# A change to a kernel

A Trainium2 kernel in Tile. Each change is traced through the code before it is run; then its result is given, and at the end why.

## The inputs

From the reference program:

~~~python
D_MODEL = 1024
BATCH = 1
SEQ = 512
DEPTH = 2
CHUNK = 64
N_META = 16
N_HEADS_A = 8
HEAD_DIM = 64
D_A = N_HEADS_A * HEAD_DIM
N_IDX_HEADS = 8
IDX_DIM = HEAD_DIM
TOPK_MAX = 256
POOL_WINDOWS = (2, 4, 8, 16)
N_POOL_GROUPS = len(POOL_WINDOWS)
D_B = D_MODEL // 2
POOL_GROUP_DIM = D_B // N_POOL_GROUPS
Q_BLOCK = 128
ROPE_THETA = 10000.0
EPS = 1e-6
NEG_INF = -1e30
IN_WIDTHS = (D_A, HEAD_DIM, HEAD_DIM, D_A, D_B, D_B, N_IDX_HEADS * IDX_DIM, IDX_DIM, N_IDX_HEADS, 2 * D_MODEL)
D_IN = sum(IN_WIDTHS)
kernel_name = 'hybrid_dsa_pool_gated_block'
_drawn_inputs = setup_inputs
def setup_inputs(seed: int = 0) -> dict:
    key = jax.random.key(seed)
    ks = jax.random.split(key, 12)
    def nrm(k, shape, scale):
        return scale * jax.random.normal(k, shape, jnp.float32)
    return {
        'x': nrm(ks[0], (BATCH, SEQ, D_MODEL), 1.0),
        'meta_tokens': nrm(ks[1], (N_META, D_MODEL), 1.0),
        'norm_gain': 1.0 + nrm(ks[2], (DEPTH, D_MODEL), 0.05),
        'w_in': nrm(ks[3], (DEPTH, D_MODEL, D_IN), D_MODEL ** -0.5),
        'q_norm_gain': 1.0 + nrm(ks[4], (DEPTH, HEAD_DIM), 0.05),
        'k_norm_gain': 1.0 + nrm(ks[5], (DEPTH, HEAD_DIM), 0.05),
        'pool_w': nrm(ks[6], (DEPTH, N_POOL_GROUPS, POOL_GROUP_DIM, POOL_GROUP_DIM), POOL_GROUP_DIM ** -0.5),
        'pool_b': nrm(ks[7], (DEPTH, D_B), 0.02),
        'pool_scale': 1.0 + nrm(ks[8], (DEPTH, D_B), 0.1),
        'w_branch_a': nrm(ks[9], (DEPTH, D_A, D_MODEL), D_A ** -0.5),
        'w_branch_b': nrm(ks[10], (DEPTH, D_B, D_MODEL), D_B ** -0.5),
        'w_out': nrm(ks[11], (DEPTH, D_MODEL, D_MODEL), D_MODEL ** -0.5),
    }
def setup_inputs(seed=0):
    import zlib
    import numpy as np
    out = dict(_drawn_inputs(seed))
    spreads = {}
    factors = {'q_norm_gain': 8.0, 'k_norm_gain': 8.0, 'pool_b': 6.016}
    for name, (base, spread) in spreads.items():
        noise = np.random.default_rng([zlib.crc32(name.encode()), seed]).standard_normal(out[name].shape)
        drawn = base * np.exp(spread * noise) if base else spread * noise
        out[name] = jnp.asarray(drawn.astype(out[name].dtype))
    for name, factor in factors.items():
        out[name] = (out[name] * factor).astype(out[name].dtype)
    return out
~~~

## The kernel

This version passes the check below. Parts that the changes do not touch are left out, as marked.

~~~python
from collections import deque
from contextlib import ExitStack, nullcontext
import concourse.bass as bass
import concourse.tile as tile
from concourse import mybir
from concourse._compat import with_exitstack
F32 = mybir.dt.float32
F32R = mybir.dt.float32r
AF = mybir.ActivationFunctionType
OP = mybir.AluOpType
AX = mybir.AxisListType
D = 1024
KT = D // 128
T = 528
NM = 16
NH = 8
HD = 64
EPS = 1e-6
BIG = 1e30
TAKEN = -3e38
IDX_SCALE = (NH ** -0.5) * (HD ** -0.5)
TOK = [(0, 16), (16, 128), (144, 128), (272, 128), (400, 128)]
HB = 272
NCOL = 968
LB = 6
PB = 4
TB = 5
R_ATT = (1.95, 1.7)
FULL = 1.0
CAP = 1.5
W0 = 3
LAG0 = 2
LAG1 = 2
LAG2 = 3
LAG3 = 3
FI = 8
QN = 2
R_IDX = 3
UF = 2
LEAD = 5
NK = [144, 272, 400, 528]
KPARTS = [[(0, 144)], [(0, 272)], [(0, 400)], [(0, 272), (272, 256)]]
KV = 200
class Metered:
    def __init__(self, engine, cost):
        self.engine, self.cost, self.us = engine, cost, 0.0
    def __getattr__(self, name):
        fn = getattr(self.engine, name)
        def call(*a, **k):
            self.us += self.cost(name, *a)
            return fn(*a, **k)
        return call
def cols(ap):
    n = 1
    for d in ap.shape[1:]:
        n *= d
    return n
def pe_cost(name, out, a, b):
    if name == "transpose":
        return 0.082 if a.dtype == F32R else 0.107
    n = cols(b)
    if a.dtype == F32R:
        return max(n / 2167, 0.107)
    return 4 * n / 2400 / (2 if out.shape[0] <= 64 else 1)
def dve_cost(name, out, a=None, *rest):
    if name == "memset":
        return 0.1
    n = max(cols(out), cols(a))
    return 0.15 + n * (0.00052 if name in ("tensor_copy", "tensor_scalar") else 0.00104)
@with_exitstack
def tile_block(ctx: ExitStack, tc: tile.TileContext, x, meta, w_in, pool_w, w_a, w_b, w_out, rows, hgain, c_tab, out):
    nc = tc.nc
    act, gp = nc.scalar, nc.gpsimd
    pe, dve = Metered(nc.tensor, pe_cost), Metered(nc.vector, dve_cost)
    one = ctx.enter_context(tc.tile_pool(name="one", bufs=1))
    wpool = ctx.enter_context(tc.tile_pool(name="wpool", bufs=2))
    tmp = ctx.enter_context(tc.tile_pool(name="tmp", bufs=2))
    psum = ctx.enter_context(tc.tile_pool(name="psum", bufs=4, space=bass.MemoryType.PSUM))
    ctx.enter_context(tc.manual_schedule(engines={mybir.EngineType.PE, mybir.EngineType.DVE}))
    def f(ap):
        return ap.bitcast(F32)
    BANKS = {"d": 3, "a": 4, "v": 1}
    def bank(tag, dt=F32):
        return psum.tile([128, 512], dt, tag=tag, name=tag, bufs=BANKS[tag])
    def w_rows(w, c0, cols):
        return w.rearrange("(k p) e -> p k e", p=128)[:, :, c0:c0 + cols]
    chunks = []
    mixed, by_dma, plain, turned = set(), set(), set(), set()
    for l in range(2):
        wi = w_rows(w_in[l], 0, w_in.shape[2])
        turned |= {len(chunks) + i for i in (0, 2, 7, 10)}
        chunks.append([(wi[:, :, 2176:2432], 0)])
        plain.add(len(chunks))
        chunks.append([(wi[:, :, 512:640], 0), (wi[:, :, 2688:2816], 128)])
        mb = [3784, 4040, 4296, 4552]
        order = [2432, 1664, 1920, 1408, 1152, 0, 640, 896, 256]
        chunks += [[(wi[:, :, c:c + 256], 0)] for c in order]
        chunks += [[(w_rows(w_b[l], c, 512), 0)] for c in (0, 512)]
        by_dma |= set(range(len(chunks) - 10, len(chunks))) - turned
        mixed |= set(range(len(chunks), len(chunks) + 8))
        chunks += [[(wi[:, :, c:c + 256], 0)] for c in (*mb, 2760, 3016, 3272, 3528)]
        chunks += [[(w_rows(w_a[l], c, 512), 0)] for c in (0, 512)]
        chunks += [[(w_rows(w_out[l], c, 256), 0)] for c in (0, 256, 512, 768)]
    W = {"load": 0, "prep": 0, "use": 0}
    raws, ready = {}, {}
    def w_place():
        c = W["load"]
        W["load"] += 1
        kt = chunks[c][0][0].shape[1]
        raws[c] = [wpool.tile([128, kt // 2, 2048 // kt], F32, tag="raw", name="raw", bufs=4) for s in range(2)]
        return c
    def w_fetch(c, s):
        kt = chunks[c][0][0].shape[1]
        for src, o in chunks[c]:
            nc.sync.dma_start(raws[c][s][:, :, o:o + src.shape[2]], src[:, s * kt // 2:(s + 1) * kt // 2, :])
    def w_load():
        if W["load"] < len(chunks):
            c = w_place()
            for s in range(2):
                w_fetch(c, s)
    prep_q = deque()
    hold = [10 ** 6]
    popped = [0]
    progress = {}
    def prep_one():
        popped[0] += 1
        prep_q.popleft()()
    def w_tile():
        return wpool.tile([128, 1024], F32R, tag="w", name="w", bufs=8)
    def w_prep_enqueue(casts_first=False, after=None):
        c = W["prep"]
        if c >= len(chunks):
            return
        W["prep"] += 1
        kt = chunks[c][0][0].shape[1]
        cols = 2048 // kt
        if c in plain:
            return
        ready[c] = {}
        if c in mixed:
            prep_q.extend(mixed_prep(c))
            return
        parts = ready[c] = ([], [])
        def split(which):
            t = w_tile()
            if c in turned:
                parts[which].extend(t.rearrange("p (a k e) -> p k a e", a=2, k=4)[:, k] for k in range(4))
                return t.rearrange("p (a h d) -> p a h d", a=2, d=32)
            t = t.rearrange("p (k e) -> p k e", e=cols)
            parts[which].extend(t[:, k] for k in range(kt // 2))
            return t
        def raw_of(s):
            return raws[c][s].rearrange("p k (h a d) -> p a (k h) d", a=2, d=32) if c in turned else raws[c][s]
        his = {}
        def high(s):
            his[s] = split(0)
            act.copy(his[s], raw_of(s))
        def low(s):
            dve.tensor_sub(split(1), raw_of(s), f(his[s]))
            if s == 1:
                del raws[c]
                w_load()
        def second():
            low(0)
            high(1)
        def minus(s):
            t = split(1)
            act.activation(t, raws[c][s], AF.Copy, scale=-1.0)
            gp.dma_start(t, raws[c][s], accum_op=OP.add)
        def plus(s):
            t = split(0)
            act.copy(t, raws[c][s])
            if s == 1:
                del raws[c]
                w_load()
        def highs():
            with tc.issue_after(after) if after else nullcontext():
                high(0)
                high(1)
# ... lines 180 to 183 left out
        else:
            prep_q.extend((lambda: high(0), second, lambda: low(1)))
    def mixed_prep(c):
        r0, r1 = raws[c]
# ... lines 188 to 190 left out
        def hi(n):
            t = w_tile().rearrange("p (s k e) -> p s k e", s=2, k=4)
            ops[n] = t
            act.copy(t[:, 0], blk[src[n]])
        def lo(n):
            dve.tensor_sub(ops[n][:, 1], blk[src[n]], f(ops[n][:, 0]))
        def mix(eng, to, x, y, op):
            eng.tensor_tensor(blk[to], blk[x], blk[y], op=op)
        def i0():
            hi("a11")
        def i1():
            lo("a11")
            mix(dve, "a11", "a11", "a21", OP.subtract)
            hi("a12")
        def i2():
            lo("a12")
            blk["s2"] = tmp.tile([128, 544], F32, tag="L", name="s2", bufs=LB)[:, :512].rearrange(
                "p (k e) -> p k e", k=4)
            mix(dve, "s2", "a22", "a11", OP.subtract)
            mix(dve, "a21", "a21", "a22", OP.add)
        def i3():
            hi("s2")
        def i4():
            lo("s2")
            mix(dve, "a12", "a12", "s2", OP.subtract)
            hi("s1")
        def i5():
            lo("s1")
            hi("s3")
        def i6():
            lo("s3")
            hi("s4")
        def i7():
            lo("s4")
            hi("a22")
        def i8():
            lo("a22")
            del raws[c]
            w_load()
        def counted(fn):
            def item():
                fn()
                progress[c] += 1
            return item
        progress[c] = 0
        return [counted(fn) for fn in (i0, i1, i2, i3, i4, i5, i6, i7, i8)]
    def flush_prep():
        while prep_q:
            prep_one()
    def chunk(ahead=True):
        flush_prep()
        c = W["use"]
        W["use"] += 1
        if ahead:
            w_prep_enqueue()
        return ready.pop(c)
    pend = deque()
    fill = deque()
    count = [0]
    rate = [1]
    def later(fn, n=2):
        pend.append((count[0] + n, fn))
    def pump(n=1):
        for _ in range(n):
            while fill:
                try:
                    next(fill[0])
                    break
                except StopIteration:
                    fill.popleft()
# ... lines 261 to 263 left out
    def half_done():
        credit[0] += rate[0] / 2
        n = int(credit[0])
        credit[0] -= n
        pump(n)
    def group_done():
        count[0] += 1
        due = [p for p in pend if p[0] <= count[0]]
        for p in due:
            pend.remove(p)
        for p in due:
            p[1]()
        if prep_q and hold[0]:
            hold[0] -= 1
            prep_one()
        half_done()
        spare[0] += FULL * (pe.us - seen[0]) - (dve.us - seen[1])
        spare[0] = min(spare[0], CAP)
        seen[0], seen[1] = pe.us, dve.us
        while spare[0] > 0 and sel:
            before = dve.us
            try:
                next(sel[0])
            except StopIteration:
                sel.popleft()
            spare[0] -= dve.us - before
        seen[1] = dve.us
    def flush():
        while pend:
            pend.popleft()[1]()
    def drain():
        while fill:
            pump()
    consts = one.tile([128, NCOL], F32, name="consts")
    par = one.tile([32, 128], F32, name="par")
    start = one.tile([128, 2, D], F32, tag="D", name="start")
# ... lines 300 to 303 left out
    warm = one.tile([128, 1], F32, name="warm")
    ones = one.tile([128, 1], F32, name="ones")
    dve.memset(ones, 1.0)
    act.activation(warm, ones, AF.Exp)
    idle = tmp.tile([128, 544], F32R, tag="L", name="idle", bufs=LB)
    gp.memset(f(idle), 0.0)
    gp.tensor_copy(idle[:, :512], f(idle[:, :512]))
    def spin(n):
        ps = bank("d")
        for _ in range(n):
            pe.matmul(ps[:, :512], idle[:, :128], idle[:, :512], start=True, stop=True)
    spin(W0)
    gains = one.tile([128, 2, 64], F32, name="gains")
    gq = one.tile([128, 2, 2], F32, name="gq")
    xt = one.tile([128, 4, D], F32, tag="C", name="xt")
    dma = nc.sync.dma_start
    dma(xt[:, 0, :], x[0, 0:128, :])
    dma(xt[:, 1, :], x[0, 128:256, :])
    first, kv = w_place(), w_place()
    w_fetch(kv, 0)
    dma(consts[:, 128:], c_tab[:, 128:])
    dma(gains, bass.AP(tensor=hgain.tensor, offset=hgain.offset + 128, ap=[[0, 128], [64, 2], [1, 64]]))
    for h in range(4):
        dma(gq[32 * h:32 * h + 32].rearrange("p l a -> p (l a)"),
            bass.AP(tensor=hgain.tensor, offset=hgain.offset, ap=[[1, 32], [32, 4]]))
    w_fetch(kv, 1)
    for s in range(2):
        w_fetch(first, s)
    for t in range(2, 4):
        dma(xt[:, t, :], x[0, t * 128:(t + 1) * 128, :])
    ident = consts[:, 0:128]
    rect = consts[:, 128:192].rearrange("p (g c) -> p g c", g=4)
# ... lines 336 to 339 left out
    identr = one.tile([128, 128], F32R, name="identr")
    act.copy(identr, ident)
    mhalf = one.tile([128, 1], F32, name="mhalf")
    dve.memset(mhalf, -0.5)
    parT = one.tile([128, 32], F32, name="parT")
    psc = one.tile([128, 8], F32, name="psc")
    RES = [one.tile([128, KT, T], F32, tag="R", name="res")]
    dram = ctx.enter_context(tc.tile_pool(name="dram", bufs=1, space=bass.MemoryType.DRAM))
    KK = one.tile([128, 2, T], F32R, name="KK")
    KI = {}
    V = one.tile([128, 4, 64], F32, name="V")
    VM = one.tile([16, 64], F32, name="VM")
    wab = one.tile([128, 4, NH], F32, name="wab")
    wsg = one.tile([128, 4, NH], F32, name="wsg")
    CS = one.tile([128, 2, T], F32, name="CS")
    heads4 = one.tile([128, 4], F32, name="heads4")
    alt = one.tile([128, 1], F32, name="alt")
    BV = one.tile([128, 4, 2, 64], F32, name="BV")
    RQ = one.tile([128, 4, NH], F32, name="RQ")
    qm = one.tile([128, NH, 16], F32R, name="qm")
    rqm = one.tile([128, 1], F32, name="rqm")
    NR = one.tile([128, 4, NH], F32, name="NR")
    def small(n, name):
        return tmp.tile([128, n], F32, tag=f"sm{n}", name=name, bufs=6)
    def sheet(n, name):
        if n > HB:
            return tmp.tile([128, 544], F32, tag="L", name=name, bufs=LB)
        return tmp.tile([128, HB], F32, tag="tt", name=name, bufs=TB)
    def ptile(name, dt=F32):
        return tmp.tile([128, 512], dt, tag="P", name=name, bufs=PB)
    def turned_tables():
        dve.tensor_tensor(heads4, hmask[:, ::2], hmask[:, 1::2], op=OP.add)
        for h in range(4):
            gp.memset(alt[32 * h:32 * h + 32], 2.0 * (h % 2) - 1.0)
        for c, tab in enumerate((ctab, stab)):
            for ts_ in ((0, 1, 2), (3, 4)):
                tp = bank("a")
# ... lines 377 to 383 left out
    def inv_rms(o, i, eng=gp):
        half = mhalf[:o.shape[0], :1].to_broadcast(list(o.shape))
        if i is not None:
            eng.tensor_scalar(o, i, EPS, None, op0=OP.add)
        gp.tensor_tensor(o, o, half, op=OP.pow)
    hhi = one.tile([128, KT, T], F32R, name="hhi")
    hlo = one.tile([128, KT, T], F32R, name="hlo")
    H = hhi, hlo
    NF = [None]
    def norm_half(l, hf, rstd, lag=1, pool=(1, 3, 5, 7)):
# ... lines 394 to 398 left out
        if hf == 0:
            NF[0] = [one.tile([128, 4, T], F32, tag=tag, name="nf") for tag in ("Ahi", "Alo")]
        nf = [NF[0][k // 4][:, k % 4, a:a + n] for k in range(KT)]
        for k in range(KT + lag):
            if k < KT:
                t = nf[k]
                dve.scalar_tensor_tensor(t, RES[0][:, k, a:a + n], parT[:, l * 8 + k:l * 8 + k + 1], rb[:, :n],
# ... lines 406 to 411 left out
    def plain_mm(ps, t, k, raw):
        s, m = TOK[t]
        pe.matmul(ps[:m, :KV], NF[0][k // 4][:, k % 4, s:s + m], raw[k // 4][:, k % 4, :KV], start=k == 0,
                  stop=k == KT - 1)
    def plain_trio(raw, mid):
        pss = [bank("v"), bank("d"), bank("d")]
        for k in range(KT):
            for t in (1, 2):
                plain_mm(pss[t], t, k, raw)
        mid()
        for k in range(KT):
            plain_mm(pss[0], 0, k, raw)
        return pss
    def plain_group(t, raw):
        ps = bank("d")
        for k in range(KT):
            plain_mm(ps, t, k, raw)
            if k == 3:
                half_done()
        return ps
    def dense(w, mt_, a, n, rhs=H, kt=KT, late=False, turn=False):
        ps = bank("d")
        def part(wk):
            if turn:
                return wk[:, mt_]
            return wk[:, mt_ * 128:(mt_ + 1) * 128]
        steps = [(w[0], r, k) for k in range(kt) for r in rhs] + [(w[1], rhs[0], k) for k in range(kt)]
        if late:
            steps.sort(key=lambda e: e[1] is rhs[1])
        parts = max(n * kt // 1024, 1)
        for e, (ww, r, k) in enumerate(steps):
            pe.matmul(ps[:, :n], part(ww[k]), r[:, k, a:a + n], start=e == 0, stop=e == len(steps) - 1)
            if (e + 1) % (len(steps) // parts) == 0 and e + 1 < len(steps):
                (group_done if (e + 1) * 4 // len(steps) == 2 and parts == 4 else half_done)()
        return ps
    def kv_post(l, t, ps):
        s, m = TOK[t]
        p2 = ps[:m, :256].rearrange("p (g c) -> p g c", g=2)[:, :, 0:64]
        sq = tmp.tile([128, 64], F32, tag="tt", name="sq", bufs=TB)
# ... lines 451 to 454 left out
        t1 = tmp.tile([128, HB], F32, tag="tt", name="t1", bufs=TB)
        t2 = tmp.tile([128, HB], F32, tag="tt", name="t2", bufs=TB)
# ... lines 457 to 470 left out
            def meta_values():
                rp = bank("a")
                pe.matmul(rp[:, :64], repl, VM, start=True, stop=True)
                for h in range(NH):
                    dve.tensor_scalar(BV[:, h // 2, h % 2, :], rp[:, :64], hmask[:, h:h + 1], None, op0=OP.mult)
            later(meta_values, 3)
        gp.tensor_tensor(t1[:m, :128], t1[:m, :128], t2[:m, :128], op=OP.add)
        ks = ptile("ks", F32R)[:, :512].rearrange("p (j c) -> p j c", j=4)
        k4 = ks[:m].rearrange("p (g a) (b d) -> p g a b d", g=2, b=2)
        b1 = v1[:, :, None, :].to_broadcast([m, 2, 2, 64])
        def second():
            dve.tensor_scalar(t1[:m, :64], t1[:m, :64], rk[:m], None, op0=OP.mult)
            act.copy(k4[:, :, 0], b1)
        def third():
            dve.tensor_sub(k4[:, :, 1], b1, f(k4[:, :, 0]))
        def trans():
            tp = bank("a", F32R)
            for j in range(4):
                pe.transpose(tp[:, j * 128:j * 128 + m], ks[:m, j, :], identr[:m, :m])
            t4 = f(tp).rearrange("p (g j c) -> p g j c", g=2, j=2)
            act.copy(KK[:, :, s:s + m], t4[:, 0, :, :m])
            act.copy(KI[0][:, :, s:s + m], t4[:, 1, :, :m])
        later(second, 1)
        later(third, 2)
        later(trans, 4)
    def query_pair(l, g, hf, w, normed, dst, between=None):
        a, n = (HB, T - HB) if hf else (0, HB) if normed and l == 0 else (16, HB - 16)
        M, sq = [None, None], [None, None]
        via = dram.tile([128, 4, n], F32, name=f"via{l}{g}{hf}{int(normed)}")
        rows_of = via.rearrange("(s a d) h t -> s h d a t", s=2, a=2)
        def first(b, ps):
            m = M[b] = tmp.tile([128, 544], F32, tag="L", name="turned", bufs=LB)[:, :2 * n].rearrange(
                "p (c n) -> p c n", c=2)
            p2 = ps[:, None, :n].to_broadcast([128, 2, n])
            if normed:
                dve.scalar_tensor_tensor(m, p2, gq[:, l, b:b + 1], CS[:, :, a:a + n], op0=OP.mult, op1=OP.mult)
                sq[b] = tmp.tile([128, HB], F32, tag="tt", name="sq", bufs=TB)[:, :n]
                act.activation(sq[b], ps[:, :n], AF.Square, scale=HD ** -0.5)
            else:
                dve.tensor_tensor(m, p2, CS[:, :, a:a + n], op=OP.mult)
            if b:
                gp.tensor_tensor(M[0][:, 0], M[0][:, 0], m[:, 1], op=OP.subtract)
                gp.tensor_tensor(M[0][:, 1], M[0][:, 1], m[:, 0], op=OP.add)
        parts = []
        def part(name):
            if 2 * n > 512:
                return tmp.tile([128, 544], F32R, tag="L", name=name, bufs=LB)
            return ptile(name, F32R)
        def second():
            t = part("qhi")[:, :2 * n].rearrange("p (c n) -> p c n", c=2)
            parts.append(t)
            act.copy(t, M[0])
            if normed:
                dve.tensor_add(sq[0], sq[0], sq[1])
        def third():
            t = part("qlo")[:, :2 * n].rearrange("p (c n) -> p c n", c=2)
            for h in range(4):
                dma(rows_of[0, h], f(parts[0][32 * h:32 * h + 32]))
            dve.tensor_sub(t, M[0], f(parts[0]))
            parts.append(t)
            if normed:
                norms()
        def norms():
            sp = bank("a")
            for x_ in range(2):
                o = TOK[1 + 2 * hf + x_][0] - a
                pe.matmul(sp[:, 4 * x_:4 * x_ + 4], sq[0][:, o:o + 128], heads4, start=True, stop=True)
            r = RQ[:, 2 * hf:2 * hf + 2, 4 * g:4 * g + 4]
            dve.tensor_scalar(r, sp[:, :8].rearrange("p (t h) -> p t h", t=2), EPS, None, op0=OP.add)
            gp.tensor_tensor(r, r, mhalf[:, :, None].to_broadcast([128, 2, 4]), op=OP.pow)
            if a == 0:
                qm2 = tmp.tile([128, 4, 16], F32, tag="qm2", name="qm2", bufs=1)
                dve.tensor_tensor(qm2, heads4[:, :, None].to_broadcast([128, 4, 16]),
                                  sq[0][:, None, 0:16].to_broadcast([128, 4, 16]), op=OP.mult)
                def meta_norms():
                    sp = bank("a")
                    o = slice(64 * g, 64 * g + 64)
                    pe.matmul(sp[o, 0:1], qm2.rearrange("p h c -> p (h c)"), ones, start=True, stop=True)
                    dve.tensor_scalar(rqm[o], sp[o, 0:1], EPS, None, op0=OP.add)
                later(meta_norms, 1)
        def fourth():
            for h in range(4):
                dma(rows_of[1, h], f(parts[1][32 * h:32 * h + 32]))
        def fifth():
            todo = [(dst[x_], TOK[1 + 2 * hf + x_][0] - a, 128) for x_ in range(2)]
            if a == 0:
                todo.append((qm[:, 4 * g:4 * g + 4], 0, 16))
            for d, o, m in todo:
                gp.dma_start(d, via[:, :, o:o + m])
        for b in range(2):
            ps = dense(w, b, a, n, turn=True)
            later(lambda b=b, ps=ps: first(b, ps), 1)
            if b:
                for k, fn in enumerate((second, third, fourth, fifth)):
                    later(fn, 2 + k)
            if between:
                between(b)
            group_done()
    SC = {}
    def index_steps(i, g, qS):
        n = NK[i]
        for hh in range(4):
            h = 4 * g + hh
            r = tmp.tile([128, 544], F32, tag="L", name="r", bufs=LB)
            for o, w in KPARTS[i]:
                ps = bank("a")
                pe.matmul(ps[:, :w], qS[:, hh, :], KI[0][:, 0, o:o + w], start=True, stop=False)
                pe.matmul(ps[:, :w], qS[:, hh, :], KI[0][:, 1, o:o + w], start=False, stop=True)
                e = min(w, n - o)
                act.activation(r[:, n - 1::-1] if i == 0 else r[:, o:o + e], ps[:, :e], AF.Relu,
                               scale=wab[:, i, h:h + 1])
            later(lambda h=h, r=r: accumulate(i, h, r), 1)
            yield
    def accumulate(i, h, r):
        n = NK[i]
        if h == 0:
            SC[i] = tmp.tile([128, n], F32, tag=f"sc{i}", name=f"sc{i}", bufs=1)
            dve.tensor_scalar(SC[i], r[:, :n], wsg[:, i, 0:1], 0.0, op0=OP.mult, op1=OP.add)
        else:
            dve.scalar_tensor_tensor(SC[i], r[:, :n], wsg[:, i, h:h + 1], SC[i], op0=OP.mult, op1=OP.add)
        if h == NH - 1:
            if i == 0:
                dve.memset(SC[i][0:64, 0:64], BIG)
            else:
                dve.memset(SC[i][0:64, n - 64:n], -BIG)
            if i % 2:
                sel.append(topk_steps([i - 1, i]))
    def topk_steps(tiles):
        for rnd in range(16):
            now = [i for i in tiles if i or rnd < 2]
            m8 = {}
            for i in now:
                m8[i] = small(8, "m8")
                dve.max(m8[i], SC[i])
            yield
            for i in now:
                dve.match_replace(SC[i], m8[i], SC[i], TAKEN)
            yield
        for i in tiles:
            dve.tensor_scalar(SC[i], SC[i], TAKEN, BIG, op0=OP.not_equal if i else OP.is_equal, op1=OP.mult)
            if i == 0:
                dve.memset(SC[0][0:64, 0:64], BIG)
        yield
    QS = {}
    SIL = {}
    split_q = []
    def attention(ensure):
        st, pvs, pms, turned = {}, {}, {}, []
        def logits(u):
            i, j = divmod(u, 4)
            if j == 0:
                ensure(i)
                pms[i] = tmp.tile([128, NH, 16], F32, tag="pm", name="pm")
                dve.tensor_scalar(NR[:, i], RQ[:, i], -1.0, None, op0=OP.mult)
            st[u] = []
            for hh in range(2):
                h = 2 * j + hh
                qS = QS[i, h // 4][:, h % 4, :]
                for pi, (o, w) in enumerate(KPARTS[i]):
                    ps = bank("a")
                    pe.matmul(ps[:, :w], qS, KK[:, 0, o:o + w], start=True, stop=False)
                    pe.matmul(ps[:, :w], qS, KK[:, 1, o:o + w], start=False, stop=True)
                    st[u].append((hh, pi, o, w, ps))
        def soft(u):
# ... lines 635 to 637 left out
            L = {}
            for hh, pi, o, w, ps in st[u]:
                if pi == 0:
                    L[hh] = tmp.tile([128, 544], F32, tag="L", name="lt", bufs=LB)
# ... lines 642 to 651 left out
        def scale(u):
            i, j = divmod(u, 4)
            n = NK[i]
            L, sm = st[u]
            rs = small(2, "rs")
            dve.reciprocal(rs, sm)
            for hh in range(2):
                act.activation(L[hh][:, 16:n], L[hh][:, 16:n], AF.Copy, scale=rs[:, hh:hh + 1])
                (gp if j < 3 else dve).tensor_scalar(pms[i][:, 2 * j + hh, :], L[hh][:, 0:16], rs[:, hh:hh + 1], None, op0=OP.mult)
            st[u] = L
        def turn(u):
            i = u // 4
            L = st[u]
            pts = []
            for b0 in range(1, i + 2, 2):
                bs = [b for b in (b0, b0 + 1) if b <= i + 1]
                tp = bank("a")
                for x_, b in enumerate(bs):
                    for p in range(2):
                        c = (2 * x_ + p) * 128
                        pe.transpose(tp[:, c:c + 128], L[p][:, TOK[b][0]:TOK[b][0] + 128], ident)
                pt = ptile("pt")[:, :512].rearrange("p (a c) -> p a c", a=4)
                act.copy(pt[:, :2 * len(bs)], tp[:, :256 * len(bs)].rearrange("p (a c) -> p a c", c=128))
                pts.append((bs, pt))
            st[u] = pts
        def values(u):
            i, j = divmod(u, 4)
            if j == 0:
                pvs[i] = bank("v")
            for bs, pt in st.pop(u):
                for x_, b in enumerate(bs):
                    for p in range(2):
                        pe.matmul(pvs[i][64 * p:64 * p + 64, j * 128:(j + 1) * 128], V[:, b - 1, :],
                                  pt[:, 2 * x_ + p, :], start=j == 0 and b == 1, stop=False, skip_group_check=True)
        def meta_turn(i):
            tp = bank("a")
            pe.transpose(tp[:, :128], pms[i].rearrange("p h c -> p (h c)"), ident)
            pt = tmp.tile([128, 128], F32, tag="ptm", name="ptm", bufs=1)
            act.copy(pt, tp[:, :128])
            pms[i] = pt
        def meta_values(i):
            for j in range(4):
                pe.matmul(pvs[i][:, j * 128:(j + 1) * 128], BV[:, j].rearrange("p a d -> p (a d)"), pms[i],
                          start=False, stop=True, skip_group_check=True)
        def gated(i):
            s = TOK[i + 1][0]
            dst = SIL["a"][:, :, s:s + 128]
            dve.tensor_tensor(dst, pvs[i].rearrange("p (a c) -> p a c", a=4), dst, op=OP.mult)
            split_q.append((s, 128))
        for u in range(-1, 17):
# ... lines 702 to 708 left out
            if u >= 1:
                turned.append(u - 1)
                if u % 4 == 0 or (u > 8 and u % 2 == 0):
                    while turned:
                        values(turned.pop(0))
                if u % 4 == 0:
                    meta_values(u // 4 - 1)
# ... lines 716 to 723 left out
    def meta_attn():
        ps = bank("a")
        q = qm.rearrange("p h c -> p (h c)")
        pe.matmul(ps[:, :16], q, KK[:, 0, 0:16], start=True, stop=False)
        pe.matmul(ps[:, :16], q, KK[:, 1, 0:16], start=False, stop=True)
        yield
        mn, sm, nq = small(1, "mmn"), small(1, "msm"), small(1, "mnq")
        inv_rms(rqm, None)
        lt = tmp.tile([128, 544], F32, tag="L", name="lt", bufs=LB)
        dve.tensor_reduce(mn, ps[:, :16], axis=AX.X, op=OP.min)
        dve.tensor_scalar(nq, rqm, -1.0, None, op0=OP.mult)
        dve.tensor_tensor(mn, mn, rqm, op=OP.mult)
        act.activation(lt[:, :16], ps[:, :16], AF.Exp, scale=nq, bias=mn, accum_out=sm)
        yield
        rs = small(1, "mrs")
        dve.reciprocal(rs, sm)
        dve.tensor_scalar(lt[:, :16], lt[:, :16], rs, None, op0=OP.mult)
        yield
        tp = bank("a")
        pe.transpose(tp[:16, :128], lt[:, :16], ident)
        pt = ptile("pt")[:, :128].rearrange("p (a b c) -> p a b c", a=4, b=2)
        act.copy(pt[:16], tp[:16, :128].rearrange("p (a b c) -> p a b c", a=4, b=2))
        yield
        pv = bank("v")
        for p in range(2):
            pe.matmul(pv[64 * p:64 * p + 64, :64], VM, pt[:16, :, p, :], start=True, stop=True)
        yield
        dst = SIL["a"][:, :, 0:16]
        dve.tensor_tensor(dst, pv[:, :64].rearrange("p (a c) -> p a c", a=4), dst, op=OP.mult)
        split_q.append((0, 16))
        yield
    def sums_of_h(l, s0, n2):
        ts_ = one.tile([128, 2, 2, 4, T // 2], F32R, tag="R", name="hsum")
        c0, c1 = slice(s0, s0 + n2), slice(s0 + n2, s0 + 2 * n2)
        far = dram.tile([128, 2, 2, 2, n2], F32, name=f"far{l}")
        nf = NF[0]
        t1_ = []
        def sums(g):
            k = slice(2 * g, 2 * g + 2)
            a0, a1, b0, b1 = nf[0][:, k, c0], nf[0][:, k, c1], nf[1][:, k, c0], nf[1][:, k, c1]
            dve.tensor_tensor(a0, a1, a0, op=OP.subtract)
            dve.tensor_tensor(a1, b1, a1, op=OP.subtract)
            dve.tensor_tensor(b1, b1, a0, op=OP.subtract)
            dma(far[:, 0, g], a0)
            act.copy(ts_[:, 1, 0, k, :n2], a1)
            act.copy(ts_[:, 0, 0, k, :n2], b1)
        def lows(g):
            k = slice(2 * g, 2 * g + 2)
            a1, b0, b1 = nf[0][:, k, c1], nf[1][:, k, c0], nf[1][:, k, c1]
            dve.tensor_tensor(b0, b0, b1, op=OP.subtract)
            dma(far[:, 1, g], b0)
            dve.tensor_sub(ts_[:, 1, 1, k, :n2], a1, f(ts_[:, 1, 0, k, :n2]))
            dve.tensor_sub(ts_[:, 0, 1, k, :n2], b1, f(ts_[:, 0, 0, k, :n2]))
        back = {}
        def fetch(w, g):
            if (w, g) == (0, 1):
                back[w, g] = [(slice(k, k + 1), sheet(n2, "hsheet")[:, None, :n2]) for k in (2, 3)]
            else:
                t = tmp.tile([128, T], F32, tag="B", name="hsheet", bufs=8) if w == 0 else sheet(T, "hsheet")
                back[w, g] = [(slice(2 * g, 2 * g + 2), t[:, :2 * n2].rearrange("p (k c) -> p k c", k=2))]
            for k, t in back[w, g]:
                dma(t, far[:, w, g, k.start - 2 * g:k.stop - 2 * g])
        def high(w, g):
            if w == 0 and not t1_:
                t1_.append(one.tile([128, 2, 4, T // 2], F32R, tag="Alo", name="hsum1"))
            for k, t in back[w, g]:
                act.copy(H[0][:, k, c1] if w else t1_[0][:, 0, k, :n2], t)
        def low(w, g):
            for k, t in back.pop((w, g)):
                hi, lo = [H[s][:, k, c1] if w else t1_[0][:, s, k, :n2] for s in range(2)]
                dve.tensor_sub(lo, t, f(hi))
# ... lines 795 to 797 left out
        def last_sum():
            for g in range(2):
                high(0, g)
            for g in range(2):
                low(0, g)
# ... lines 803 to 812 left out
    ROLES = [(0, 1, 2), (2, 0, 1), (1, 2, 0)]
    NEEDS = {"a11": 1, "a12": 2, "s2": 4, "s1": 5, "s3": 6, "s4": 7, "a22": 8}
    def mix_gates(zb, ta, s0, n2, operands, splits, alos):
        base = popped[0] - progress[W["use"]]
        for q in range(8):
# ... lines 818 to 822 left out
            U, S, X = (bs[r] for r in ROLES[q % 3])
            done = [0]
            def product(ps, name, start):
                while progress[c] <= NEEDS[name]:
                    prep_one()
                B, wt = operands[name], ops[name]
                for k in range(4):
                    for e, (x, y) in enumerate(((0, 0), (0, 1), (1, 0))):
                        pe.matmul(ps[:, :n2], wt[:, x, k], B(y, k), start=start and k == e == 0,
                                  stop=k == 3 and e == 2, skip_group_check=True)
            def end():
                done[0] += 1
                group_done()
                while prep_q and (popped[0] < base + 9 * q + LEAD + done[0] * 9 // 7 or (q == 7 and done[0] > 4)):
                    prep_one()
            def gate(eh, t, src, in_sheet):
                j = 2 * q + eh
                cs = slice(s0 + t * n2, s0 + (t + 1) * n2)
                if q < 4:
                    th = src if in_sheet else sheet(n2, "th")[:, :n2]
                    act.activation(th, src, AF.Tanh, scale=0.5)
                    d = zb[:, j, cs]
                    later(lambda: dve.scalar_tensor_tensor(d, th, 1.0, d, op0=OP.add, op1=OP.mult), 2)
                else:
                    act.activation(ta[j - KT][:, cs], src, AF.Tanh, scale=0.5)
            def total(eh, t, ps, part):
                o = sheet(n2, "c")[:, :n2]
                dve.tensor_tensor(o, ps[:, :n2], part, op=OP.add)
                gate(eh, t, o, True)
            def out(ps, name):
                o = sheet(n2, name)[:, :n2]
                act.copy(o, ps[:, :n2])
                return o
            if q >= 4:
                for j in (2 * q - KT, 2 * q + 1 - KT):
                    ta[j] = tmp.tile([128, T], F32, tag="B", name="ta", bufs=8)
# ... lines 859 to 883 left out
    ss0 = one.tile([128, 5], F32, name="ss0")
    rstd = one.tile([128, 5], F32, name="rstd0")
    dve.memset(ss0, 1.0)
    def x_half(hf, after=None):
# ... lines 888 to 896 left out
        for t in ts_:
            s, m = TOK[t]
            src = mt if t == 0 else xt[:, t - 1, :]
            kk = KT if t == 0 else 4
            for k0 in range(0, KT, kk):
                tp = bank("v" if t == 0 else "a")
                if (t, k0) == (1, 0):
# ... lines 904 to 914 left out
    x_half(0)
    halved = norm_half(0, 0, rstd, KT, ())
    gp.tensor_scalar(gains, gains, -0.125, None, op0=OP.mult)
    hooks = {0: lambda: None}
    for l in range(2):
        full = [(0, 0, HB, 0), (1, HB, T - HB, 0)]
        halves = full if l == 0 else [(1, 16, T - 16, 0)]
        KI[0] = one.tile([128, 2, T], F32R, tag="C", name="KI")
        rate[0] = R_IDX
        def index_queries(hf, g, w, between=None):
            qi = [tmp.tile([128, 4, 128], F32R, tag="B", name="qi", bufs=8) for _ in range(2)]
            query_pair(l, g, hf, w, False, qi, between)
            for x_ in range(2):
                later(lambda x_=x_: fill.append(index_steps(2 * hf + x_, g, qi[x_])), FI - 1)
        kv = W["use"] + 1
        pss = plain_trio(raws[kv], hooks[0])
        if l == 0:
            w_prep_enqueue(True)
        w = chunk()
        W["use"] += 1
        if l == 0:
            x_half(1, halved)
        for t in range(3):
            later(lambda t=t, ps=pss[t]: kv_post(l, t, ps), 1)
        group_done()
        if l:
            hooks[1]()
        def second_half(b):
            nonlocal halved
            if (l, b) == (0, 0):
                halved = norm_half(0, 1, rstd, LAG1)
                turned_tables()
        index_queries(0, 0, w, second_half)
        for t in (3, 4):
            ps = plain_group(t, raws[kv])
            later(lambda t=t, ps=ps: kv_post(l, t, ps), 1)
            group_done()
        del raws[kv]
        w_load()
        w_prep_enqueue(True, None if l else halved)
        index_queries(1, 0, w)
        w = chunk()
        kept = dram.tile([128, KT, T], F32, name=f"kept{l}")
        def keep(t):
            for k in (2 * t, 2 * t + 1):
                dma(kept[:, k, :], RES[0][:, k, :])
        for hf in range(2):
            index_queries(hf, 1, w, lambda b, hf=hf: keep(2 * hf + b))
        s0, n2 = (0, T // 2) if l == 0 else (16, (T - 16) // 2)
        early, late, last_sum, operands = sums_of_h(l, s0, n2)
        def queries(g):
            w = chunk()
            for hf in range(2):
                dst = [tmp.tile([128, 4, 128], F32R, tag="B", name="qq", bufs=8) for _ in range(2)]
                QS[2 * hf, g], QS[2 * hf + 1, g] = dst
                query_pair(l, g, hf, w, True, dst)
        sb = one.tile([128, 4, T], F32, tag="D", name="silb")
        for c in range(2):
            w = chunk()
            for mi in range(2):
                j = 2 * c + mi
                for hf, a, n, o in halves:
                    ps = dense(w, mi, a, n)
                    th = sheet(n, "th")
                    act.activation(th[:, :n], ps[:, :n], AF.Tanh, scale=0.5)
                    later(lambda th=th, ps=ps, j=j, a=a, n=n: dve.scalar_tensor_tensor(
                        sb[:, j, a:a + n], th[:, :n], 1.0, ps[:, :n], op0=OP.add, op1=OP.mult), 1)
                    group_done()
                    if hf and early:
                        early.popleft()()
        pw = tmp.tile([128, 4, 128], F32, tag="B", name="pw", bufs=8)
        nc.sync.dma_start(pw, pool_w[l].rearrange("g c d -> c g d"))
        mhi = one.tile([128, 4, T], F32R, tag="Ahi", name="mhi")
        mlo = one.tile([128, 4, T], F32R, tag="Alo", name="mlo")
        def finish(j, u, cur):
            dve.scalar_tensor_tensor(cur[:, 16:544], cur[:, 16:544], 1.0 / (2 << j), u[:, 16:544], op0=OP.mult,
                                     op1=OP.subtract)
        def mix(j, u, pj, l=l, pw=pw, sb=sb, mhi=mhi, mlo=mlo, halves=halves):
            b = parT[:, 16 + 4 * l + j:17 + 4 * l + j]
            s = psc[:, 4 * l + j:4 * l + j + 1]
            pss = []
            for hf, a, n, o in halves:
                ps = bank("a")
                pe.matmul(ps[:, :n], pw[:, j, :], pj[:, 16 + a:16 + a + n], start=True, stop=True)
                pss.append(ps)
            def second():
                for (hf, a, n, o), ps in zip(halves, pss):
                    d = sb[:, j, a:a + n]
                    dve.scalar_tensor_tensor(d, ps[:, :n], b, d, op0=OP.add, op1=OP.mult)
                    act.activation(mhi[:, j, a:a + n], d, AF.Copy, scale=s)
            def third():
                for hf, a, n, o in halves:
                    dve.scalar_tensor_tensor(mlo[:, j, a:a + n], sb[:, j, a:a + n], s, f(mhi[:, j, a:a + n]),
                                             op0=OP.mult, op1=OP.subtract)
            later(second, 1)
            later(third, 2)
        drain()
        for c in (1, 0):
            w = chunk()
            for mi in (1, 0):
                j = 2 * c + mi
                u = tmp.tile([128, 544], F32, tag="L", name="u", bufs=LB)
                gp.memset(u[:, 0:16], 0.0)
                for hf, a, n, o in full:
                    ps = dense(w, mi, a, n)
                    act.copy(u[:, 16 + a:16 + a + n], ps[:, :n])
                    group_done()
                cur, other = u, None
                for e in range(j + 1):
                    d = 1 << e
                    lo_ = 2 * d - 1
                    nxt = other if other is not None else tmp.tile([128, 544], F32, tag="L", name="us", bufs=LB)
                    gp.tensor_tensor(nxt[:, lo_:544], cur[:, lo_:544], cur[:, lo_ - d:544 - d], op=OP.add)
                    other = cur if cur is not u else None
                    cur = nxt
                gp.tensor_tensor(cur[:, 16:32], cur[:, 16:32], rect[:, j, :], op=OP.mult)
                later(lambda j=j, u=u, cur=cur: finish(j, u, cur), UF + j // 2)
                later(lambda j=j, u=u, cur=cur: mix(j, u, cur), UF + 1 + j // 2)
        zb = one.tile([128, KT, T], F32, tag="C", name="zb")
        ta = {}
        queries(0)
        sa = one.tile([128, 4, T], F32, tag="D", name="sila")
        SIL["a"] = sa
        for c in range(2):
            w = chunk()
            for mi in range(2):
                j = 2 * c + mi
                for hf, a, n, o in halves:
                    ps = dense(w, mi, a, n)
                    th = sheet(n, "th")
                    act.activation(th[:, :n], ps[:, :n], AF.Tanh, scale=0.5)
                    later(lambda th=th, ps=ps, j=j, a=a, n=n: dve.scalar_tensor_tensor(
                        sa[:, j, a:a + n], th[:, :n], 1.0, ps[:, :n], op0=OP.add, op1=OP.mult), 1)
                    group_done()
        queries(1)
        def attend():
            def ensure(i):
                while len(sel) > (1 if i < 2 else 0):
                    try:
                        next(sel[0])
                    except StopIteration:
                        sel.popleft()
            yield from attention(ensure)
            if l == 0:
                yield from meta_attn()
        fill.append(attend())
        rate[0] = R_ATT[l]
        for _ in range(2):
            late.popleft()()
        late.appendleft(lambda: None)
        for c in range(2):
            w = chunk()
            if c == 1:
                hold[0] = 5
            for mi in range(4):
                j = 4 * c + mi
                for hf, a, n, o in halves:
                    ps = dense(w, mi, a, n, (mhi, mlo), 4)
                    act.copy(zb[:, j, a:a + n], ps[:, :n])
                    if late and (l == 1 or hf):
                        late.popleft()()
                    group_done() if hf else half_done()
        hold[0] = 10 ** 6
        last_sum()
        ahi = one.tile([128, 4, T], F32R, tag="Ahi", name="ahi")
        alo = one.tile([128, 4, T], F32R, tag="Alo", name="alo")
        alo_q = []
        def splits():
            while split_q:
                a, n = split_q.pop(0)
                act.copy(ahi[:, :, a:a + n], sa[:, :, a:a + n])
                alo_q.append((a, n))
        def alos(keep=0):
            while len(alo_q) > keep:
                a, n = alo_q.pop(0)
                dve.tensor_sub(alo[:, :, a:a + n], sa[:, :, a:a + n], f(ahi[:, :, a:a + n]))
        mix_gates(zb, ta, s0, n2, operands, splits, alos)
        drain()
        splits()
        alos()
        flush()
        for c in range(2):
            w = chunk()
            for mi in range(4):
                j = 4 * c + mi
                for hf, a, n, o in (halves if l == 0 else [(0, 16, HB - 16, 0), (1, HB, T - HB, 0)]):
                    ps = dense(w, mi, a, n, (ahi, alo), 4, True)
                    d = ta[j][:, a:a + n]
                    dve.scalar_tensor_tensor(d, d, 1.0, ps[:, :n], op0=OP.add, op1=OP.mult)
                    dve.tensor_add(d, d, zb[:, j, a:a + n])
                    act.copy(hhi[:, j, a:a + n], d)
                    if j < KT - 1:
                        gp.tensor_sub(hlo[:, j, a:a + n], d, f(hhi[:, j, a:a + n]))
                    else:
                        dve.tensor_sub(hlo[:, j, a:a + n], d, f(hhi[:, j, a:a + n]))
                    if hf:
                        group_done()
                if c == 0:
                    if mi == 0:
                        RES[0] = one.tile([128, KT, T], F32, tag="R", name="res")
                    for k in (2 * mi, 2 * mi + 1):
                        dma(RES[0][:, k, :], kept[:, k, :])
        if l == 0:
            sq = tmp.tile([128, 544], F32, tag="L", name="sqs", bufs=LB)
            mm = one.tile([128, 5], F32, name="msq")
            dve.memset(mm, 1.0)
            def out_group(w, mi, j, halves):
                for hf, a, n, o in halves:
# ... lines 1123 to 1127 left out
                    elif j < KT - 1:
                        t = tmp.tile([128, HB], F32, tag="tt", name="tq", bufs=TB)
                        act.activation(t[:, :n], d, AF.Square, scale=D ** -0.5)
                        gp.tensor_tensor(sq[:, a:a + n], sq[:, a:a + n], t[:, :n], op=OP.add)
                    else:
                        t = last[hf] = tmp.tile([128, HB], F32, tag="tt", name="tl", bufs=TB)
# ... lines 1134 to 1136 left out
            def stats(hf):
                sp = bank("a")
                for t in ((0, 1, 2) if hf == 0 else (3, 4)):
                    s, m = TOK[t]
                    o = s - hf * HB
                    pe.matmul(sp[:m, t:t + 1], sq[:, s:s + m], ones, start=True, stop=False)
                    pe.matmul(sp[:m, t:t + 1], last[hf][:, o:o + m], ones, start=False, stop=True)
                c = slice(0, 3) if hf == 0 else slice(3, 5)
                for m, cc in ((16, slice(0, 1)), (128, slice(1, 3))) if hf == 0 else ((128, c),):
                    dve.tensor_scalar(mm[:m, cc], sp[:m, cc], EPS, None, op0=OP.add)
                inv_rms(mm[:, c], None)
# ... lines 1148 to 1164 left out
        else:
            for c in range(4):
                w = chunk()
                for t in range(1, 5):
# ... lines 1169 to 1174 left out
                    rt = tmp.tile([128, HB], F32, tag="tt", name="rt", bufs=TB)
                    act.copy(rt[:, :256], tp[:, :256])
                    ps = bank("d")
                    for k in range(KT):
                        for jj, (h, ww) in enumerate(((hhi, w[0]), (hhi, w[1]), (hlo, w[0]))):
                            pe.matmul(ps[:, :256], h[:, k, s:s + m], ww[k], start=k == 0 and jj == 0,
                                      stop=k == KT - 1 and jj == 2)
                    ot = tmp.tile([128, HB], F32, tag="tt", name="ot", bufs=TB)
                    dve.scalar_tensor_tensor(ot[:, :256], ps[:, :256], 0.5, rt[:, :256], op0=OP.mult, op1=OP.add)
                    nc.sync.dma_start(out[0, s - 16:s + 112, c * 256:(c + 1) * 256], ot[:, :256])
                    group_done()
_INS = ['x', 'meta_tokens', 'w_in', 'pool_w', 'w_branch_a', 'w_branch_b', 'w_out']
_OUT = (1, 512, 1024)
_INV_FREQ = [
# ... lines 1189 to 1192 left out
def _tables():
# ... lines 1194 to 1204 left out
    tab[:16, 192:320] = np.tile(np.eye(16), (1, 8))
    tab[:, 320:328] = np.repeat(np.eye(8), 16, axis=0)
    for t, (a, n) in enumerate(TOK):
        tab[:n, 328 + 64 * t:392 + 64 * t] = c[a:a + n]
        tab[:n, 648 + 64 * t:712 + 64 * t] = s[a:a + n]
    return tab
def kernel(**inputs):
# ... lines 1212 to 1220 left out
    for name, a in given:
        arrays[f"in_{name}_dram"] = a
        args.append(nc.dram_tensor(f"in_{name}_dram", a.shape, mybir.dt.from_np(a.dtype), kind="ExternalInput").ap())
    args.append(nc.dram_tensor("out_0_dram", _OUT, F32, kind="ExternalOutput").ap())
# ... lines 1225 to 1229 left out
~~~

## The check

Each version is built for the chip and then run in the instruction-level simulator with its race detector on. The run must end, and the outputs must be finite and agree with the reference within bounds. A version can fail by a data race, a semaphore race, a deadlock, NaN or inf, wrong values, a read of memory that it has not written, or a refusal by the build. The simulator fills memory that was never written with NaN and refuses most reads of bytes that still belong to an earlier tile. Tile gives a tile its slot at its first write; tiles of one tag take their slots in the order in which the code first writes them, while other ready work may be reordered; a deadlock over slots is found when the kernel is built.

## Change 1, to the kernel above

~~~diff
--- before.py
+++ after.py
@@ -33,7 +33,7 @@
 LAG1 = 2
 LAG2 = 3
 LAG3 = 3
-FI = 8
+FI = 6
 QN = 2
 R_IDX = 3
 UF = 2
@@ -88,12 +88,12 @@
     mixed, by_dma, plain, turned = set(), set(), set(), set()
     for l in range(2):
         wi = w_rows(w_in[l], 0, w_in.shape[2])
-        turned |= {len(chunks) + i for i in (0, 2, 7, 10)}
+        turned |= {len(chunks) + i for i in (0, 2, 5, 10)}
         chunks.append([(wi[:, :, 2176:2432], 0)])
         plain.add(len(chunks))
         chunks.append([(wi[:, :, 512:640], 0), (wi[:, :, 2688:2816], 128)])
         mb = [3784, 4040, 4296, 4552]
-        order = [2432, 1664, 1920, 1408, 1152, 0, 640, 896, 256]
+        order = [2432, 1664, 1920, 0, 1408, 1152, 640, 896, 256]
         chunks += [[(wi[:, :, c:c + 256], 0)] for c in order]
         chunks += [[(w_rows(w_b[l], c, 512), 0)] for c in (0, 512)]
         by_dma |= set(range(len(chunks) - 10, len(chunks))) - turned
@@ -524,10 +524,11 @@
                 dve.tensor_add(sq[0], sq[0], sq[1])
         def third():
             t = part("qlo")[:, :2 * n].rearrange("p (c n) -> p c n", c=2)
-            for h in range(4):
-                dma(rows_of[0, h], f(parts[0][32 * h:32 * h + 32]))
             dve.tensor_sub(t, M[0], f(parts[0]))
             parts.append(t)
+            for s, p in enumerate(parts):
+                for h in range(4):
+                    dma(rows_of[s, h], f(p[32 * h:32 * h + 32]))
             if normed:
                 norms()
         def norms():
@@ -549,9 +550,6 @@
                     dve.tensor_scalar(rqm[o], sp[o, 0:1], EPS, None, op0=OP.add)
                 later(meta_norms, 1)
         def fourth():
-            for h in range(4):
-                dma(rows_of[1, h], f(parts[1][32 * h:32 * h + 32]))
-        def fifth():
             todo = [(dst[x_], TOK[1 + 2 * hf + x_][0] - a, 128) for x_ in range(2)]
             if a == 0:
                 todo.append((qm[:, 4 * g:4 * g + 4], 0, 16))
@@ -561,7 +559,7 @@
             ps = dense(w, b, a, n, turn=True)
             later(lambda b=b, ps=ps: first(b, ps), 1)
             if b:
-                for k, fn in enumerate((second, third, fourth, fifth)):
+                for k, fn in enumerate((second, third, fourth)):
                     later(fn, 2 + k)
             if between:
                 between(b)
@@ -982,6 +980,7 @@
                     group_done()
                     if hf and early:
                         early.popleft()()
+        queries(0)
         pw = tmp.tile([128, 4, 128], F32, tag="B", name="pw", bufs=8)
         nc.sync.dma_start(pw, pool_w[l].rearrange("g c d -> c g d"))
         mhi = one.tile([128, 4, T], F32R, tag="Ahi", name="mhi")
@@ -1030,9 +1029,7 @@
                 gp.tensor_tensor(cur[:, 16:32], cur[:, 16:32], rect[:, j, :], op=OP.mult)
                 later(lambda j=j, u=u, cur=cur: finish(j, u, cur), UF + j // 2)
                 later(lambda j=j, u=u, cur=cur: mix(j, u, cur), UF + 1 + j // 2)
-        zb = one.tile([128, KT, T], F32, tag="C", name="zb")
         ta = {}
-        queries(0)
         sa = one.tile([128, 4, T], F32, tag="D", name="sila")
         SIL["a"] = sa
         for c in range(2):
@@ -1057,6 +1054,7 @@
             yield from attention(ensure)
             if l == 0:
                 yield from meta_attn()
+        zb = one.tile([128, KT, T], F32, tag="C", name="zb")
         fill.append(attend())
         rate[0] = R_ATT[l]
         for _ in range(2):
~~~

### Trace

1. Hunks in order.
 - `FI` 8 to 6: the count at which `index_steps` enters `fill`.
 - `turned` index 7 to 5 and `order` with column 0 as chunk 5: the query weights of heads 0-3 come before the two pooling chunks.
 - `third` stores both `qhi` and `qlo` to `via`; old `fourth` goes, and `fifth` becomes `fourth`. Touches tags L and P and the DRAM tile `via`.
 - `queries(0)` moves from after the pooling chunks to just after the `silb` groups. Touches, among others, tags B (`qq`), L, P, tt and banks d and a.
 - The `zb` tile() call (tag C) moves down to just before `fill.append(attend())`.

2. Chunk numbering. Per layer: 0 is 2176 (turned), 1 plain, 2 is 2432 (turned), 3 and 4 are 1664 and 1920, 5 is 0 (turned), 6 is 1408, 7 is 1152, 8 and 9 are 640 and 896, 10 is 256 (turned). Uses in code: `silb` takes 3 and 4, `queries(0)` takes 5, pooling `for c in (1, 0)` takes 6 (1408, c=1) and 7 (1152, c=0), `sila` takes 8 and 9, `queries(1)` takes 10. Every user gets its own columns, and chunk 5 has the form that `turn=True` reads.

3. Does `index_steps` read `qi` before it is written? Call C the count when b=1 registers its stages. `fourth` (the gp DMA into `qi`) is due at C+4. `group_done` brings the count to C+1, and the append is `later(..., FI - 1)` = C+1+5 = C+6. The write is traced before the read.

4. Does it read `KI` too early? Let c0 be the count at which the first `kv_post` calls are registered. They run at c0+1 and `trans` at c0+5. The first append is at c0+8 (C = c0+2). Tokens t=3 and t=4 get their `trans` at c0+8 and c0+9, while tiles 2 and 3 enter `fill` at c0+12 (C = c0+6). All columns are written by then.

5. Are the `qi` readers all traced before `qq` takes their B slots? Appends fall at c0+8, +12, +14 and +16, 8 steps each. `R_IDX = 3` pumps 1.5 per half, 3 per count. The first 8 finish before c0+12; the other 24 need 8 counts, to about c0+20. `silb` ends at c0+19, in layer 1 too, since `n=512` makes `parts=4` with an inner `group_done`. The last steps are pumped in the first `dense` of `queries(0)`, and the first `qq` write comes at c0+24. Eight `qi` slots are freed in time, and `pw` follows four `qq`.

6. New store grouping in `third`. `parts` holds [qhi, qlo] after `parts.append(t)`. `enumerate` gives s=0 and s=1, the same `rows_of[s, h]` indices as before, and `t` is written by `dve.tensor_sub` before its DMA. `fourth` reads `via` one count later through tracked dependencies. Nothing is left unwritten.

7. Tag L (`LB = 6`) in the index phase: between c0+8 and c0+9 the live tiles are M[0] of pair (1,0), M[0] of pair (0,1) and three `r`, which is 5; the older M[1] frees through gp. In `queries(0)` of layer 0 the `r` tiles are accumulated at c0+20 before `first` adds M[0]. Then M[0], M[1], qhi and the next M[0] make 4. This count does not exceed 6.

8. `zb` shares tag C with `KI`. A slot is taken at first write, and that is the `act.copy(zb...)` of the w_b chunks. Nothing between the old and new place uses `zb`, so this hunk closes.

9. What did `queries(0)` separate at its old place? It stood between the pooling groups, which use `sb`, and the first writes of `sa`. Both are `one.tile([128, 4, T], F32, tag="D", ...)` in a pool with `bufs=1`: one slot. `sa`'s first write needs every access to `sb` to be over.

10. Last accesses of `sb`. Call X the count after the last pooling dense (c=0, mi=0, j=0). `finish` is due at X+UF+0 = X+2. `mix` is due at X+UF+1 = X+3. It registers `later(second, 1)` = X+4 and `later(third, 2)` = X+5. `second` does `dve.scalar_tensor_tensor(d, ps[:, :n], b, d, ...)` with `d = sb[:, j, ...]`; `third` reads `sb[:, j, a:a + n]` on DVE.

11. First write of `sa` in the old code: `queries(0)` makes four `group_done` calls (two halves, two b), so the count is X+4. The first `sila` dense registers its lambda for X+5. At X+5 `due` keeps the order of `pend`; `third` was registered at X+3, before the lambda, so `third` is issued first. In layer 0 the old order fits exactly.

12. First write of `sa` in the new code, layer 0: after X come `ta = {}`, the `sa` tile() call and `w = chunk()`, and no `group_done`. `chunk` runs `flush_prep`, which does not touch `pend` or `count`. The first dense (n=272, parts = 272*8//1024 = 2) makes only a `half_done` inside. The lambda `dve.scalar_tensor_tensor(sa[:, j, a:a + n], th..., ps...)` is registered at X for X+1 and issued at that `group_done`.

13. DVE order is therefore: write of `sa` (X+1), `finish(0)` (X+2), `second` of j=0 on `sb` (X+4), `third` (X+5). For j=1, registered at X-2, `mix` is at X+1 with `second` and `third` at X+2 and X+3, also after the `sa` write.

14. Can the scheduler lift `second` above the `sa` write? `tc.manual_schedule(engines={PE, DVE})` keeps DVE in code order. The `sa` write waits for the release of `sb`; the release waits for `second` and `third` of j=1 and j=0; they stand behind the `sa` write in the same ordered stream. That is a cycle. The closure default `sb=sb` keeps the old tile, so those accesses do name the slot's earlier tenant. PE has a further edge, since the `mix` matmuls also come after the waiting point. `chunk`, `later` and `group_done`, which set the counts between X and X+1, are printed.

15. Weighing. Weight order, `FI`, store merging, `qi`/`qq` slots and `zb` all close. The slot cycle on tag D is fixed by code order, arises in layer 0 on every schedule, and is met while slots are assigned at build, before any value is computed. The forecast is a deadlock over slots.

Verdict before the run: it deadlocks (chance of passing: 4 in 100).

### Result

The version deadlocked.

~~~text
DeadlockException: Deadlock detected!
Tile res_4514 (needed by I-4515, InstDMACopy from kernel.py::1114) is waiting for a slot of tag 'R' of pool 'one' (bufs=1); all of that tag's slots are held by hsum_869.
Tile w_2079 (needed by I-2080, InstTensorCopy from kernel.py::157) is waiting for a slot of tag 'w' (without tag= or offset=, a tile's tag is its name) of pool 'wpool' (bufs=8); all of that tag's slots are held by w_1741, w_1780, w_1829, w_1866, w_1918, w_1962, w_1999, w_2039.
Tile sila_1881 (needed by I-1917, InstTensorScalarPtr from kernel.py::51) is waiting for a slot of tag 'D' of pool 'one' (bufs=1); all of that tag's slots are held by silb_871.
Tile raw_2149 (needed by I-2151, InstDMACopy from kernel.py::115) is waiting for a slot of tag 'raw' (without tag= or offset=, a tile's tag is its name) of pool 'wpool' (bufs=4); all of that tag's slots are held by raw_1868, raw_1869, raw_2041, raw_2042.
If the tiles on a line above must be live at the same time, raise bufs= for their tag or give some of them another tag.
  line 1223, in kernel: with tile.TileContext(nc) as tc:
~~~

## Trying a fix

Steps 9 to 14 found it: `sila_1881` (I-1917) waits for tag D, bufs=1, held by `silb_871`, whose last DVE accesses follow that write; the res, w and raw lines are likely downstream. A repair must issue all pending `mix` stages before `sila`; flushing keeps `queries(0)` early.

~~~diff
--- before.py
+++ after.py
@@ -1030,4 +1030,5 @@
                 later(lambda j=j, u=u, cur=cur: finish(j, u, cur), UF + j // 2)
                 later(lambda j=j, u=u, cur=cur: mix(j, u, cur), UF + 1 + j // 2)
+        flush()
         ta = {}
         sa = one.tile([128, 4, T], F32, tag="D", name="sila")
~~~

At count X `pend` holds mix 1, second 2, third 2, finish 0 and mix 0; `flush()` runs them and the stages they append, so every `sb` access precedes the `sa` write in both layers. The new risk is tag a: mix 1 joins the banks of mix 2, then second 2 frees two before mix 0, so four of four. `pw` is also done before `queries(1)`. What remains is a hidden slot fault in the left-out sums and preparation lines; a pass is likely. Chance of passing: 84 in 100.

The patched version passed the check.

The run confirms that `flush()` ends the deadlock; the patched version was not run on a chip. It cures the fault and keeps the change's hunks; no run tested one alone. The pending pooling stages are no longer written between the `sila` groups but all before them. "must issue all pending `mix` stages" is too strong: delaying the `sa` write would also do. "four of four" holds in layer 0; layer 1's `halves` takes one bank per `mix`.

## Why change 1 failed

The rule is that a one-slot tag passes to its next tile only when the old tile's last access can be issued before the new tile's first write. `one` has `bufs=1`, and `manual_schedule` keeps DVE in written order.

Before the change, `queries(0)` stood between pooling and `sa`. Its four `group_done` calls moved the first `sa` write to X+5 in layer 0 and X+6 in layer 1, behind `third` of j=0, which was registered earlier.

On a chip. The build stops while the instructions are being ordered, so no program exists and nothing reaches a chip.

The trace in hindsight. The forecast was right. Steps 9 to 14 decided it. Three side claims are false. Step 5: "`pw` follows four `qq`" goes by the tile() calls. By first write `pw` comes first: its DMA stands right after `queries(0)`, at c0+23, while the first `qq` is written at c0+24. Step 7: "M[0], M[1], qhi and the next M[0] make 4" omits `qlo`, which also takes L since 2*272 = 544; at C+3 M[0], `qhi`, `qlo` and the next M[0] and M[1] make 5, still within 6. Step 14: "the `mix` matmuls also come after the waiting point" holds for j=0 only; j=1's is registered earlier and issued at X+1 ahead of the `sa` write. Steps 13 and 14 also leave out `third` of j=2 at X+2. The patched version keeps the early `queries(0)`, the weight order, `FI = 6`, the merged stores and the moved `zb`, and it passes with them together.

To carry over. When a block of groups is moved from between two tiles that share a one-slot tag, count the `group_done` calls left and compare the due count of the new tile's first write with that of the old tile's last deferred access on an engine kept in written order; at equal due counts the one registered first is issued first.
